# A change to a kernel

A Trainium2 kernel in raw Bass. Each change is traced through the code before it is run; then its result is given, and at the end why.

## The inputs

From the reference program:

~~~python
D_MODEL = 1024
BATCH = 1
SEQ = 512
DEPTH = 1
DEC_BATCH = 8
DEC_SEQ = 1
PAST_LEN = 1024
PAGE_SIZE = 128
MIX_WIDTH = D_MODEL
MLA_WIDTH = D_MODEL // 2
POOL_WIDTH = MIX_WIDTH - MLA_WIDTH
MLA_HEADS = 4
V_HEAD = MLA_WIDTH // MLA_HEADS
QK_NOPE = 128
QK_ROPE = 64
Q_LORA = 384
KV_LORA = 256
MLA_SCALE = (QK_NOPE + QK_ROPE) ** -0.5
Q_BLOCK = 128
POOL_WINDOWS = (2, 4, 8, 16)
POOL_GROUPS = len(POOL_WINDOWS)
POOL_GROUP_W = POOL_WIDTH // POOL_GROUPS
POOL_STATE = max(POOL_WINDOWS) - 1
N_MEM = 256
MEM_HEADS = 4
MEM_HEAD_DIM = D_MODEL // MEM_HEADS
MEM_SCALE = MEM_HEAD_DIM ** -0.5
D_FF = -(-8 * D_MODEL // (3 * 256)) * 256
IN_WIDTH = Q_LORA + KV_LORA + QK_ROPE + POOL_WIDTH
ROPE_THETA = 10000.0
EPS = 1e-6
kernel_name = "hymba_mla_pool_memxattn_step"
~~~

The reference program's inputs, by name, type and shape:

~~~text
x_prompt: float32 [1, 512, 1024]
x_sample: float32 [8, 1, 1024]
mem_prompt: float32 [1, 256, 1024]
cache_kv_latent: float32 [1, 80, 128, 256]
cache_k_rope: float32 [1, 80, 128, 64]
cache_pool: float32 [1, 8, 15, 512]
cache_mem_k: float32 [1, 8, 256, 4, 256]
cache_mem_v: float32 [1, 8, 256, 4, 256]
page_table: int32 [8, 8]
norm_mix: float32 [1, 1024]
w_in: float32 [1, 1024, 1216]
q_norm: float32 [1, 384]
w_uq: float32 [1, 384, 768]
kv_norm: float32 [1, 256]
w_uk: float32 [1, 256, 4, 128]
w_uv: float32 [1, 256, 4, 128]
w_pool: float32 [1, 4, 128, 128]
pool_scale: float32 [1, 512]
w_out: float32 [1, 1024, 1024]
norm_x: float32 [1, 1024]
mem_norm: float32 [1, 1024]
w_xq: float32 [1, 1024, 1024]
w_mk: float32 [1, 1024, 1024]
w_mv: float32 [1, 1024, 1024]
w_xo: float32 [1, 1024, 1024]
norm_ffn: float32 [1, 1024]
w_gate: float32 [1, 1024, 2816]
w_up: float32 [1, 1024, 2816]
w_down: float32 [1, 2816, 1024]
norm_final: float32 [1024]
~~~

## The kernel

This version passes the check below. Parts that the changes do not touch are left out, as marked.

~~~python
from contextlib import ExitStack
import numpy as np
import concourse.bass as bass
from concourse import mybir
F32 = mybir.dt.float32
F32R = mybir.dt.float32r
I32 = mybir.dt.int32
U32 = mybir.dt.uint32
ALU = mybir.AluOpType
ACT = mybir.ActivationFunctionType
AX = mybir.AxisListType.X
P = 128
D = 1024
KD = D // P
TP = 512
NB = 8
T = TP + NB
TH = T // 2
HALF = [(0, TH), (TH, T)]
PROMPT = [(0, TH), (TH, TP)]
NH = 4
QL, KVL, RP, PW = 384, 256, 64, 512
NOPE = 128
QH = NOPE + RP
# ... lines 25 to 33 left out
NST = 15
EPS = 1e-6
MLA_SCALE = float(QH) ** -0.5
MEM_SCALE = float(MD) ** -0.5
BIG = -3.0e38
G_MIX, G_X, G_FFN, G_FIN, G_MEM, G_PS, G_Q, G_KV = 0, 8, 16, 24, 32, 40, 44, 47
NG = 49
NC_CONST = 3 * P + 2 * T + 4 * 16 + 1 + NB
# ... lines 42 to 53 stand in the diff
S_MV = S_MK + KD
S_XQ = S_MV + KD
S_XO = S_XQ + KD
# ... lines 57 to 62 left out
        self.at = {k: n for n, k in enumerate(keys)}
# ... lines 64 to 68 left out
def bank_order():
    o = [("gain",), ("xs",)] + [("xt", c) for c in range(KD)] + [("cp",)] + [("wuk", h) for h in range(NH)]
    for m in range(10):
        o += [("in", m, f) for f in (0, 1)]
        if m == 1:
            o += [("ssq", "n1", f) for f in (0, 1)]
        if m == 3:
            o += [("rotk", f) for f in (0, 1)]
# ... lines 77 to 90 stand in the diff
        o += [("pt",) + us[n]]
        if n + 3 < len(us):
            o += [("s",) + us[n + 3]]
# ... lines 94 to 124 left out
    return o
def val_order():
    o = [("gT",), ("xs1",)] + [("x1", c) for c in range(KD)] + [("cpT",)]
# ... lines 128 to 141 stand in the diff
    o += [("negm",) + us[0], ("negm",) + us[1], ("rs",) + us[0]]
    for n in range(len(us)):
        o += [("rs",) + v for v in us[n + 1:n + 2]] + [("negm",) + v for v in us[n + 2:n + 3]]
# ... lines 145 to 162 left out
        if m in (5, 6):
            o += [("y", t, m - 5) for t in range(5)]
    o += [("ms", "nz"), ("z", 0), ("z", 1), ("yinv",)] + [("yout", t) for t in (0, 2, 4)]
# ... lines 166 to 184 stand in the diff
            o += [("pv", h - 1)]
    o += [("pv", NH - 1), ("ot",), ("uvs",)]
    for m in range(KD):
# ... lines 188 to 203 left out
ROOTS = ["n1", "nkv", "nq", "mem", "nx", "nf", "nz"]
# ... lines 205 to 215 left out
def build(nc, a, consts, outs):
    (y_p, y_s, o_kvp, o_krp, o_poolp, o_mk, o_mv, o_kvs, o_krs, o_pools) = outs
    BANK, VAL, SPLIT = Order(bank_order()), Order(val_order()), Order(split_order())
    ctx = ExitStack()
    with ctx:
        base = -(-nc.sbuf_base // 64) * 64
        RB = T * 4
# ... lines 223 to 228 left out
        def at(name, shape, dt, offset):
            return nc.alloc_sbuf_tensor_at(name, [P] + shape, dt, offset=offset)
# ... lines 231 to 236 left out
        ident = keep("ident", [P])
        perm = keep("perm", [P])
# ... lines 239 to 243 left out
        ones = keep("ones", [P])
# ... lines 245 to 249 left out
        acc = keep("acc", [T])
# ... lines 251 to 253 left out
        rq = keep("rq", [4 + NB])
        q_scale = keep("q_scale", [4])
        ident_r = at("ident_r", [P], F32R, o_tmp + 2560)
        mask_r = at("mask_r", [P], F32R, o_tmp + 3072)
        qls = keep("qls", [2, NB, NH])
# ... lines 259 to 271 left out
        a0 = take(16 * RB)
        A_hi = at("A_hi", [KD, T], F32R, a0)
        A_lo = at("A_lo", [KD, T], F32R, a0 + KD * RB)
# ... lines 275 to 279 left out
        cT = keep("cT", [2, T])
        kr = keep("kr", [T])
        cT_hi = keep("cT_hi", [2, TP], F32R)
        cT_lo = keep("cT_lo", [2, TP], F32R)
# ... lines 284 to 287 left out
        wukT = keep("wukT", [NH, KVL])
# ... lines 289 to 294 left out
        o_ring = take(20480)
        x_nat = at("x_nat", [5, D], F32, o_ring)
        up = at("up", [4, NST + T], F32, o_ring)
        ws1 = at("ws1", [NST + T], F32, o_ring + 8576)
        ws2 = at("ws2", [NST + T], F32, o_ring + 10720)
# ... lines 300 to 307 stand in the diff
        cq = at("cq", [3, T], F32, o_ol)
        qx = at("qx", [2, T], F32, o_ol)
        krx = at("krx", [T], F32, o_ol + 3 * RB)
        kn_hi = at("kn_hi", [NH, TP], F32R, b0)
        kn_lo = at("kn_lo", [NH, TP], F32R, b0 + 8192)
        qr = at("qr", [NH, T], F32R, b0 + 16384)
        o_b3 = b0 + 16384 + 4 * RB
        pm_hi = [A_hi[:, 4 + g, :] for g in range(4)]
        pm_lo = [A_lo[:, 4 + g, :] for g in range(4)]
# ... lines 317 to 325 stand in the diff
        q_by = q_diag[:, 0:NK * NB * G16].rearrange("p (x i h) -> p x i h", i=P // SQ, h=NH)
        place = keep("place", [P + SQ])
        o_pool = where["at"]
        cp_T = at("cp_T", [4, NB * NST], F32, o_pool)
        copies = at("copies", [P // SQ, P // SQ, SQ], F32, o_pool + TPP * RP * 4)
        CB, RPB = TPP * KVL * 4, TPP * RP * 4
# ... lines 332 to 339 left out
        S = at("S", [TPP, SQ], F32, o_s)
# ... lines 341 to 349 left out
        qs = at("qs", [NH, NB], F32, take(128))
# ... lines 351 to 395 left out
        def sem(name):
            return ctx.enter_context(nc.semaphore(name))
# ... lines 398 to 404 left out
        root = sem("root")
        sums = sem("sums")
        dve_step, act_step, gp_step = sem("dve_step"), sem("act_step"), sem("gp_step")
# ... lines 408 to 416 left out
        folded = sem("folded")
        q_zero = sem("q_zero")
        q_built = sem("q_built")
# ... lines 420 to 425 stand in the diff
        prob_scaled = sem("prob_scaled")
        pad_set = sem("pad_set")
        past_mixed = sem("past_mixed")
# ... lines 429 to 436 left out
        stored = sem("stored")
# ... lines 438 to 443 left out
        def gain(row):
            return gT[:, row:row + 1]
        def full(eng, key):
            n = BANK[key]
            eng.wait_ge(bank_full[n % RING], n // RING + 1)
            return ps[:, n % RING]
        own_frees = [0] * RING
        free_count = {}
        for n, key in enumerate(bank_order()):
# ... lines 453 to 455 left out
        def freed(eng, key):
            if key[0] in BY_LOW:
                eng.wait_ge(lo, SPLIT[key] + 1)
            elif key[0] in BY_VALUE:
                eng.wait_ge(val, VAL[BY_VALUE[key[0]](*key[1:])] + 1)
            elif key[0] == "sc":
                eng.wait_ge(part_set, key[1] + 1)
            else:
                eng.wait_ge(bank_free[BANK[key] % RING], free_count[key])
# ... lines 465 to 467 left out
        w_in, w_uq, w_uv = a["w_in"][0], a["w_uq"][0], a["w_uv"][0]
        def columns(w, c0, k0=0, k1=KD, n=P):
            return w[k0 * P:k1 * P, c0:c0 + n].rearrange("(k p) n -> p k n", p=P)
# ... lines 471 to 488 stand in the diff
            for m in range(KD):
                slot(KD, P, [(0, P, columns(a[name][0], m * P))])
        for j in range(NF):
            for name in ("w_gate", "w_up"):
                slot(KD, P, [(0, P, columns(a[name][0], j * P))])
# ... lines 494 to 501 left out
        def used(eng, s):
# ... lines 503 to 511 left out
            elif s >= S_XO:
                full(eng, ("xo", s - S_XO, 1))
            elif s >= S_XQ:
                full(eng, ("xq", s - S_XQ, 1))
            elif s >= S_MK:
# ... lines 517 to 523 stand in the diff
                full(eng, ("in", s - S_IN, 1))
        def pieces(s):
            n = slots[s][0] * slots[s][1]
            return [(0, n // 2), (n // 2, n)]
        def w(s, k, c0=0, n=P):
            o = k * slots[s][1] + c0
            return whi[:, s % SPL, o:o + n], wlo[:, s % SPL, o:o + n]
# ... lines 531 to 542 left out
        def _(sp):
# ... lines 544 to 565 left out
            sp.dma_start(wuk_raw[:, :, :], a["w_uk"][0].rearrange("(k p) h n -> p k (h n)", p=P)).then_inc(wuk_in, 16)
            sp.dma_start(cp_nat[0:NB * NST, :], a["cache_pool"][0].rearrange("b t c -> (b t) c")).then_inc(cp_in, 16)
# ... lines 568 to 570 left out
            for i in range(NPG):
                rows = slice(i * P // NPG, (i + 1) * P // NPG)
                sp.dma_start(page_ids[rows, :], a["page_table"][:, i:i + 1].rearrange("b o -> o b")
                             .to_broadcast([P // NPG, NB]), allow_slow_non_contiguous=True).then_inc(ids_in, 16)
            sp.dma_start(o_pools[0, :, 0:NST - 1, :], a["cache_pool"][0, :, 1:NST, :]).then_inc(stored, 16)
# ... lines 576 to 590 left out
            for s in range(S_XO + 2, NSLOT):
                load_w(s)
                if s == S_DOWN + 6:
                    full(sp, ("u", NF - 1, 1))
                    sp.dma_start(g_row[:, :], a["norm_final"].rearrange("(o d) -> o d", o=1).to_broadcast([P, D])).then_inc(g_row_in, 16)
# ... lines 596 to 598 left out
            sp.wait_ge(stored, 16 * 7)
# ... lines 600 to 602 left out
        def _(gp):
            steps, done = [0], [0]
            def step(ins):
                steps[0] += 1
                ins.then_inc(gp_step, 1)
                gp.wait_ge(gp_step, steps[0])
            gp.memset(ones[:, :], 1.0).then_inc(ones_set, 1)
            gp.wait_ge(ones_set, 1)
            def squares(norm, src, chunks, at_):
                prev = {"n1": None, "nkv": "n1", "nq": "nkv", "nx": "nq", "nf": "nx"}[norm]
                for c in range(chunks):
                    for f in (0, 1):
                        if norm == "n1":
                            gp.wait_ge(val, VAL["x1", c] + 1 if f == 0 else VAL["xs1",] + 1)
                        else:
                            gp.wait_ge(val, VAL[src, c, f] + 1)
                        if c == 0 and prev:
                            full(gp, ("ssq", prev) if prev == "nq" else ("ssq", prev, f))
                        c0, c1 = HALF[f]
                        x = at_(c)[:, c0:c1]
                        if c == 0:
                            step(gp.tensor_tensor(acc[:, c0:c1], x, x, ALU.mult))
                        else:
                            step(gp.tensor_tensor(sq[:, :], x, x, ALU.mult))
                            ins = gp.tensor_tensor(acc[:, c0:c1], acc[:, c0:c1], sq[:, :], ALU.add)
                            if c == chunks - 1:
                                ins.then_inc(sums, 1)
                                done[0] += 1
                                gp.wait_ge(sums, done[0])
                            else:
                                step(ins)
            squares("n1", "x1", KD, lambda c: xT[:, c, :])
            full(gp, ("in", 0, 0))
            gp.memset(up[:, :, 0:NST], 0.0).then_inc(pads_set, 1)
            gp.wait_ge(pads_set, 1)
            gp.memset(kl[RP:P, 0, :].bitcast(F32), 0.0).then_inc(pads_set, 1)
            gp.memset(kl[0:RP, 1, :].bitcast(F32), 0.0).then_inc(pads_set, 1)
            gp.wait_ge(pads_set, 3)
            gp.memset(q_diag[:, :], 0.0).then_inc(q_zero, 1)
            gp.wait_ge(q_zero, 1)
# ... lines 643 to 649 stand in the diff
                             ALU.mult, ALU.add).then_inc(rows_known, 1)
            gp.wait_ge(rows_known, 1)
            for n, g in enumerate((3, 2, 1, 0)):
                gp.wait_ge(val, VAL["up", g, 1] + 1)
                if n:
                    gp.wait_ge(val, VAL["pm", g + 1] + 1)
                src = up[:, g, :]
                width = NST + T
                for lvl in range(g + 1):
                    d = 1 << lvl
                    dst = (ws1, ws2)[(g - lvl) % 2]
                    ins = gp.tensor_tensor(dst[:, 2 * d - 1:width], src[:, 2 * d - 1:width], src[:, d - 1:width - d], ALU.add)
                    if lvl == g:
                        ins.then_inc(winsum, 1)
                        gp.wait_ge(winsum, n + 1)
# ... lines 665 to 670 stand in the diff
                if b == 0:
                    full(gp, ("qd",))
                    gp.wait_ge(own_set, 2)
                    gp.wait_ge(val, VAL["sprod",] + 1)
# ... lines 675 to 681 stand in the diff
                    n = src.shape[1]
                    gp.indirect_dma_start(dst.rearrange("p j r -> p (j r)") , None, src[:, :],
                                          bass.IndirectOffsetOnAxis(row_ids[:, :][:, b:b + 1], 0)).then_inc(c_in[b], 16)
            full(gp, ("sc", NB - 1))
            gp.memset(P_pad[:, :], 0.0).then_inc(pad_set, 1)
            squares("nx", "xo1", KD, lambda c: xT[:, c, :])
            for k in (0, 1):
                full(gp, ("qb", NB - 1, k))
            gp.memset(Pv_pad[:, :], 0.0).then_inc(vpad_set, 1)
            squares("nf", "xo2", KD, lambda c: xT[:, c, :])
        @block.scalar
        def _(act):
            splits = [0]
            def split_w(s):
                if s >= NSLOT:
                    return
                act.wait_ge(w_loaded[s % RAW], landed[s])
                if s >= SPL:
                    used(act, s - SPL)
                for c0, c1 in pieces(s):
                    act.activation(whi[:, s % SPL, c0:c1], wraw[:, s % RAW, c0:c1], ACT.Copy).then_inc(w_hi, 1)
            def high(key, dst, src, scale=1.0):
                assert SPLIT[key] == splits[0], key
                splits[0] += 1
                act.activation(dst, src, ACT.Copy, scale=scale).then_inc(hi, 1)
            def after(key):
                act.wait_ge(val, VAL[key] + 1)
            def stage(key, dst, src):
                frees(act.activation(dst, src, ACT.Copy), key)
            def roots(norm, t):
                after(("ms", norm) if norm in ("mem", "nq") else ("ms", norm, 1))
                act.activation(t, t, ACT.Sqrt).then_inc(root, 1)
# ... lines 714 to 726 left out
            act.activation(copies[:, :, :, :], ident[:, :].rearrange("p (k x) -> p k x", x=SQ).unsqueeze(2)
                           .to_broadcast([P, P // SQ, P // SQ, SQ]), ACT.Copy).then_inc(copies_made, 1)
            act.activation(ident_r[:, :], ident[:, :], ACT.Copy).then_inc(mask_made, 1)
            act.activation(mask_r[:, :], mask[:, :], ACT.Copy, scale=1e-8).then_inc(mask_made, 1)
            def gained(m):
                for f, (c0, c1) in enumerate(HALF):
                    after(("cq", m, f))
                    high(("cq", m, f), cqg_hi[:, m, c0:c1], cq[:, m, c0:c1], gain(G_Q + m))
            def pooled(g):
                after(("pm", g))
                high(("pm", g), pm_hi[g], pm[:, :])
            for m in range(10):
# ... lines 739 to 805 stand in the diff
                h, i = us[n]
                b = full(act, ("s", h, i))
                after(("negm", h, i))
                frees(act.activation(prob[i][:, :], b[:, 0:(i + 1) * P], ACT.Exp, bias=stat[:, 1, i:i + 1],
                                     scale=q_scale[:, i:i + 1], accum_out=stat[:, 2, i:i + 1]), ("s", h, i))
# ... lines 811 to 848 left out
            act.activation(srow[0:SQ, 8:9], srow[0:SQ, 7:8], ACT.Exp, bias=srow[0:SQ, 5:6], scale=MLA_SCALE).then_inc(s_exp, 1)
# ... lines 850 to 942 left out
            for m in range(KD):
                for part in range(3):
                    split_w(S_DOWN + 3 * m + part + 2)
                if m == 4:
                    act.activation(y_first[0:1, :], ones[0:1, 0:1], ACT.Sqrt).then_inc(root_ready, 1)
# ... lines 948 to 955 left out
            act.activation(y_rstd[:, :], y_rstd[:, :], ACT.Sqrt).then_inc(root, 1)
# ... lines 957 to 963 left out
        def _(dve):
            steps, splits, vals = [0], [0], [0]
            def step(ins):
                steps[0] += 1
                ins.then_inc(dve_step, 1)
                dve.wait_ge(dve_step, steps[0])
            def value(key, ins):
                assert VAL[key] == vals[0], key
                vals[0] += 1
                ins.then_inc(val, 1)
# ... lines 974 to 983 left out
            def low(key, dst, src, high, g=None):
                assert SPLIT[key] == splits[0], key
                splits[0] += 1
                dve.wait_ge(hi, SPLIT[key] + 1)
                rest(dst, src, high, g).then_inc(lo, 1)
            def split_w(s):
                if s >= NSLOT:
                    return
                for i, (c0, c1) in enumerate(pieces(s)):
                    dve.wait_ge(w_hi, 2 * s + i + 1)
                    rest(wlo[:, s % SPL, c0:c1], wraw[:, s % RAW, c0:c1], whi[:, s % SPL, c0:c1]).then_inc(w_lo, 1)
            def inverse_rms(norm, width, dst):
                for f, (c0, c1) in enumerate(HALF):
                    b = full(dve, ("ssq", norm, f))
                    value(("ms", norm, f), dve.tensor_scalar(dst[:, c0:c1], b[:, 0:TH], 1.0 / width, EPS, ALU.mult, ALU.add))
                dve.wait_ge(root, ROOTS.index(norm) + 1)
# ... lines 1000 to 1014 left out
            dve.tensor_reduce(fold[:, :], ident[:, :].rearrange("p (g x) -> p x g", x=SQ), AX, ALU.add).then_inc(fold_set, 1)
            ins = dve.tensor_copy(gT[:, 0:NG], full(dve, ("gain",))[:, 0:NG])
# ... lines 1017 to 1043 left out
            def evicted(m):
                key = IN_TILES[m]
                for f, (c0, c1) in enumerate(HALF):
                    if key[0] == "cq":
                        dst = cq[:, key[1], c0:c1]
                    elif key[0] == "ckv":
                        dst = cT[:, key[1], c0:c1]
                    elif key[0] == "krx":
                        dst = krx[:, c0:c1]
                    else:
                        dst = up[:, key[1], NST + c0:NST + c1]
                    scaled(("in", m, f), dst, rstd, f, in_value(m, f))
            def gained(m):
                for f, (c0, c1) in enumerate(HALF):
                    low(("cq", m, f), cqg_lo[:, m, c0:c1], cq[:, m, c0:c1], cqg_hi[:, m, c0:c1], gain(G_Q + m))
            def pooled(g, n):
                win = WINDOWS[g]
                x, ws = up[:, g, NST:NST + T], ws1[:, NST:NST + T]
                dve.wait_ge(winsum, n + 1)
                settle()
                own(("up", g, 1))
                step(dve.scalar_tensor_tensor(pm[:, 0:TP], ws[:, 0:TP], 1.0 / win, x[:, 0:TP], ALU.mult, ALU.subtract))
                c = slice(0, win - 1)
                step(dve.tensor_tensor(ps_[:, 1:3, :].rearrange("p a b -> p (a b)")[:, c], ws[:, c], rcnt[:, g, c], ALU.mult))
                dve.tensor_tensor(pm[:, c], ps_[:, 1:3, :].rearrange("p a b -> p (a b)")[:, c], x[:, c], ALU.subtract)
                old = cp_T[:, g, :].rearrange("p (b t) -> p b t", b=NB)[:, :, NST - win + 1:NST]
                step(dve.tensor_reduce(ps_[:, 0, :], old, AX, ALU.add))
                step(dve.tensor_tensor(ps_[:, 0, :], ps_[:, 0, :], x[:, TP:T], ALU.add))
                value(("pm", g), dve.scalar_tensor_tensor(pm[:, TP:T], ps_[:, 0, :], 1.0 / win, x[:, TP:T], ALU.mult, ALU.subtract))
                low(("pm", g), pm_lo[g], pm[:, :], pm_hi[g])
            for m in range(10):
                split_w(S_IN + m + 2)
# ... lines 1076 to 1084 stand in the diff
                    dve.wait_ge(pads_set, 3)
                    for f, (c0, c1) in enumerate(PROMPT):
# ... lines 1087 to 1098 stand in the diff
                        for r in (0, 1):
                            value(("c", r, f), dve.scalar_tensor_tensor(cT[:, r, c0:c1], cT[:, r, c0:c1], gain(G_KV + r),
                                                                        rstd_kv[:, c0:c1], ALU.mult, ALU.mult))
# ... lines 1102 to 1131 stand in the diff
                    rope(qx[:, g, :], qx[:, g, :], ("rotq", g, f), f, ("qr", g, f))
                own(("qr", g, 1))
                for h in (0, 1):
                    dve.tensor_tensor(qrs[0:RP, :, 2 * g + h], qx[RP * h:RP * h + RP, g, TP:T], rq[RP * h:RP * h + RP, 4:4 + NB],
                                      ALU.mult).then_inc(qrs_set, 1)
                for f, (c0, c1) in enumerate(PROMPT):
# ... lines 1138 to 1148 stand in the diff
            dve.wait_ge(qrs_set, NH)
            def over_heads(x):
                return x.unsqueeze(2).to_broadcast([P, NB, NH])
            dve.tensor_tensor(cols[:, 0], qls[:, 0], over_heads(cT[:, 0, TP:T]), ALU.mult)
            dve.tensor_tensor(cols[:, 1], qls[:, 1], over_heads(cT[:, 1, TP:T]), ALU.mult)
            step(dve.tensor_tensor(cols[:, 2], qrs[:, :, :], over_heads(kr[:, TP:T]), ALU.mult))
            step(dve.tensor_tensor(cols[:, 0], cols[:, 0], cols[:, 1], ALU.add))
            value(("sprod",), dve.tensor_tensor(cols[:, 0], cols[:, 0], cols[:, 2], ALU.add))
            for r in (0, 1):
                dve.tensor_copy(own_c[:, r], over_heads(cT[:, r, TP:T])).then_inc(own_set, 1)
            dve.wait_ge(q_zero, 2)
# ... lines 1160 to 1167 stand in the diff
                h, i = us[n]
                b = full(dve, ("s", h, i))
                settle()
                step(dve.reduce_max(stat[:, 0, i:i + 1], b[:, 0:(i + 1) * P], AX))
                value(("negm", h, i), dve.tensor_scalar(stat[:, 1, i:i + 1], stat[:, 0, i:i + 1], q_scale[:, i:i + 1], -1.0,
                                                        ALU.mult, ALU.mult))
            def normalise(n):
# ... lines 1175 to 1178 left out
                else:
                    step(dve.reciprocal(stat[:, 3, i:i + 1], stat[:, 2, i:i + 1]))
                    value(("rs", h, i), dve.tensor_scalar(prob[i][:, :], prob[i][:, :], stat[:, 3, i:i + 1], None, ALU.mult))
            def attended(h):
                dve.wait_ge(pv_done, h + 1)
                low(("pv", h), A_lo[:, h, 0:TP], accO, A_hi[:, h, 0:TP])
# ... lines 1185 to 1191 stand in the diff
                if n + 2 < len(us):
                    maxes(n + 2)
                b = full(dve, ("pt", h, i))
                low(("pt", h, i), PT_lo[i][:, :, :], b[:, 0:(i + 1) * P].rearrange("p (j q) -> p j q", j=i + 1), PT_hi[i][:, :, :])
# ... lines 1196 to 1260 left out
            for m in range(KD):
# ... lines 1262 to 1266 left out
                if m == 1:
                    dve.wait_ge(mem_sq, 2)
                    value(("ms", "mem"), dve.tensor_scalar(mem_ss[:, 2:4], mem_ss[:, 0:2], 1.0 / D, EPS, ALU.mult, ALU.add))
                    dve.wait_ge(root, ROOTS.index("mem") + 1)
# ... lines 1271 to 1290 left out
            for m in range(KD):
# ... lines 1292 to 1297 left out
                dve.tensor_copy(qcs[:, m, :], tmp[:, 2 * (m % 2) + 1, TH - NB:TH]).then_inc(qcs_set, 1)
# ... lines 1299 to 1392 left out
            value(("ms", "nz"), dve.tensor_scalar(y_rstd[:, :], y_rstd[:, :], 1.0 / D, EPS, ALU.mult, ALU.add))
# ... lines 1394 to 1398 left out
            dve.wait_ge(root, ROOTS.index("nz") + 1)
# ... lines 1400 to 1406 left out
        def _(pe):
            uses, order = [0], bank_order()
            def out(key):
                n = BANK[key]
                assert n == uses[0], key
                uses[0] += 1
                if n >= RING:
                    freed(pe, order[n - RING])
                return ps[:, n % RING]
            def filled(ins, key):
                ins.then_inc(bank_full[BANK[key] % RING], 1)
            def after(key):
                pe.wait_ge(val, VAL[key] + 1)
            def split(key):
                pe.wait_ge(lo, SPLIT[key] + 1)
            def weights(s):
                pe.wait_ge(w_lo, 2 * (s + 1))
            def mm3(dst, left, right, first, last):
                pe.matmul(dst, left[0], right[0], start=first, stop=False)
                pe.matmul(dst, left[0], right[1], start=False, stop=False)
                return pe.matmul(dst, left[1], right[0], start=False, stop=last)
# ... lines 1428 to 1433 left out
            def sum_squares(norm, order):
                for f, (c0, c1) in enumerate(HALF):
                    pe.wait_ge(sums, 2 * order + f + 1)
# ... lines 1437 to 1465 left out
            for m in range(10):
# ... lines 1467 to 1471 left out
                if m == 3:
                    for f, (c0, c1) in enumerate(HALF):
                        after(("krx", f))
                        filled(pe.matmul(out(("rotk", f))[:, 0:TH], perm[:, :], krx[:, c0:c1], start=True, stop=True), ("rotk", f))
# ... lines 1476 to 1486 stand in the diff
                    for f, (c0, c1) in enumerate(HALF):
                        if p == 0 and i == 0:
# ... lines 1489 to 1549 stand in the diff
            pe.wait_ge(copies_made, 1)
            n = NB * NH
# ... lines 1552 to 1578 left out
            us = units()
# ... lines 1580 to 1822 left out
def constants():
    f = np.float32
    perm = np.zeros((P, P), f)
# ... lines 1826 to 1858 left out
~~~

## The check

Each version is built for the chip and then run in the instruction-level simulator with its race detector on. The run must end, and the outputs must be finite and agree with the reference within bounds. A version can fail by a data race, a semaphore race, a deadlock, NaN or inf, wrong values, a read of memory that it has not written, or a refusal by the build. The simulator fills memory that was never written with NaN and refuses most reads of bytes that still belong to an earlier tile.

## Change 1, to the kernel above

~~~diff
--- before.py
+++ after.py
@@ -42,12 +42,12 @@
 SQ = 32
 RAW, SPL = 2, 3
 RING = 7
-IN_TILES = [("ckv", 0), ("ckv", 1), ("krx",), ("cq", 0), ("cq", 1), ("cq", 2), ("up", 3), ("up", 2), ("up", 1), ("up", 0)]
+IN_TILES = [("ckv", 0), ("ckv", 1), ("krx",), ("up", 3), ("up", 2), ("up", 1), ("up", 0), ("cq", 0), ("cq", 1), ("cq", 2)]
 S_IN = 0
-S_UQ = S_IN + 10
-S_UK = S_UQ + 3
+S_UK = S_IN + 10
 S_POOL = S_UK + 1
-S_UV = S_POOL + 1
+S_UQ = S_POOL + 1
+S_UV = S_UQ + 3
 S_UVS = S_UV + 1
 S_OUT = S_UVS + 1
 S_MK = S_OUT + KD
@@ -77,14 +77,17 @@
         if m == 4:
             o += [("ssq", "nkv", f) for f in (0, 1)]
         if m == 7:
-            o += [("ssq", "nq")]
+            o += [("ct", t) for t in range(4)] + [("kt",), ("smp",)]
+        if m == 8:
+            o += [("us",), ("ut",)]
+    o += [("kn", h) for h in range(NH)]
+    o += [("py", g, f) for g in (3, 2, 1, 0) for f in (0, 1)]
     o += [("un", h, f) for h in range(NH) for f in (0, 1)]
     o += [("ur", p, f) for p in (0, 1) for f in (0, 1)]
-    o += [("kn", h) for h in range(NH)]
+    o += [("ssq", "nq")]
+    o += [("v", t) for t in range(4)]
     o += [("rotq", g, f) for g in (0, 1) for f in (0, 1)]
-    o += [("py", g, f) for g in (3, 2, 1, 0) for f in (0, 1)]
-    o += [("ct", t) for t in range(4)] + [("kt",), ("smp",), ("us",), ("ut",), ("qls",)]
-    o += [("v", t) for t in range(4)] + [("qd",)]
+    o += [("qls",), ("qd",)]
     us = units()
     o += [("s",) + u for u in us[0:3]] + [("snew",)]
     for n in range(len(us)):
@@ -128,14 +131,15 @@
     o += [("ms", "n1", f) for f in (0, 1)]
     o += [("ckv", r, f) for r in (0, 1) for f in (0, 1)]
     o += [("krx", f) for f in (0, 1)]
-    o += [("cq", m, f) for m in (0, 1) for f in (0, 1)]
+    o += [("up", g, f) for g in (3, 2) for f in (0, 1)]
     o += [("kr", f) for f in (0, 1)]
+    o += [("up", 1, f) for f in (0, 1)]
+    o += [("ms", "nkv", f) for f in (0, 1)] + [("c", r, f) for f in (0, 1) for r in (0, 1)]
+    o += [("pm", 3)] + [("up", 0, f) for f in (0, 1)] + [("pm", 2)]
+    o += [("cq", 0, f) for f in (0, 1)] + [("pm", 1)]
+    o += [("cq", 1, f) for f in (0, 1)] + [("pm", 0)]
     o += [("cq", 2, f) for f in (0, 1)]
-    o += [("ms", "nkv", f) for f in (0, 1)] + [("c", r, f) for f in (0, 1) for r in (0, 1)]
-    o += [("up", g, f) for g in (3, 2, 1) for f in (0, 1)]
-    o += [("ms", "nq"), ("rq",), ("pm", 3)]
-    o += [("up", 0, f) for f in (0, 1)] + [("pm", 2)]
-    o += [("qs", 0), ("pm", 1), ("qs", 1), ("pm", 0), ("qs", 2), ("qs", 3)]
+    o += [("ms", "nq"), ("rq",), ("qs",)]
     o += [("qr", p, f) for p in (0, 1) for f in (0, 1)]
     o += [("qls",), ("sprod",)]
     us = units()
@@ -166,19 +170,15 @@
     return o
 def split_order():
     o = [("x1", c) for c in range(KD)] + [("xs1",)]
-    o += [("cq", m, f) for m in (0, 1) for f in (0, 1)]
     o += [("kr", f) for f in (0, 1)]
-    o += [("cq", 2, f) for f in (0, 1)]
     o += [("c", r, f) for f in (0, 1) for r in (0, 1)]
-    o += [("pm", 3), ("pm", 2)]
-    for h in range(NH):
-        o += [("un", h, f) for f in (0, 1)]
-        if h < 2:
-            o += [("pm", 1 - h)]
+    o += [("pm", 3), ("pm", 2), ("pm", 1)] + [("cq", 0, f) for f in (0, 1)]
+    o += [("pm", 0)] + [("cq", m, f) for m in (1, 2) for f in (0, 1)]
     o += [("kn", h) for h in range(NH)]
+    o += [("py", g, f) for g in (3, 2, 1, 0) for f in (0, 1)]
+    o += [("un", h, f) for h in range(NH) for f in (0, 1)]
+    o += [("v", t) for t in range(4)]
     o += [("qr", g, f) for g in (0, 1) for f in (0, 1)]
-    o += [("py", g, f) for g in (3, 2, 1, 0) for f in (0, 1)]
-    o += [("v", t) for t in range(4)]
     for h, i in units():
         o += [("pt", h, i)]
         if i == 0 and h:
@@ -300,8 +300,6 @@
         pm = at("pm", [T], F32, o_ring + 12864)
         v_hi = at("v_hi", [4, PW], F32R, o_ring)
         v_lo = at("v_lo", [4, PW], F32R, o_ring + 8192)
-        us_nat = at("us_nat", [PW], F32, o_ring + 16384)
-        ut_nat = at("ut_nat", [PW], F32, o_ring + 18432)
         prob = [at(f"prob{i}", [(i + 1) * P], F32, o) for i, o in
                 enumerate((o_tmp + 1024, o_tmp + 1536, o_ring + 16384, o_ring + 17920))]
         o_ol = take(4 * RB)
@@ -317,9 +315,11 @@
         wuk_raw = at("wuk_raw", [2, NH * NOPE], F32, a0)
         gains = at("gains", [P], F32, a0 + 4096)
         cp_nat = at("cp_nat", [PW], F32, a0 + 4096 + 512)
-        c_nat = at("c_nat", [4, KVL], F32, o_b3)
-        kr_nat = at("kr_nat", [4, RP], F32, o_b3 + 4096)
-        smp_nat = at("smp_nat", [KVL + RP], F32, o_b3 + 5120)
+        c_nat = at("c_nat", [4, KVL], F32, a0 + KD * RB)
+        kr_nat = at("kr_nat", [4, RP], F32, a0 + KD * RB + 4096)
+        smp_nat = at("smp_nat", [KVL + RP], F32, a0 + KD * RB + 5120)
+        us_nat = at("us_nat", [PW], F32, a0)
+        ut_nat = at("ut_nat", [PW], F32, a0 + 2048)
         NK = (KVL + RP) // SQ
         G16 = (P // SQ) * NH
         q_diag = keep("q_diag", [NK * NB * G16 + G16])
@@ -420,6 +420,7 @@
         wuk_turned = sem("wuk_turned")
         mask_made = sem("mask_made")
         qrs_set = sem("qrs_set")
+        qs_raw = sem("qs_raw")
         copies_made = sem("copies_made")
         pv_done = sem("pv_done")
         inv_made = sem("inv_made")
@@ -471,18 +472,18 @@
         slots = []
         def slot(k, n, parts):
             slots.append((k, n, parts))
-        in_cols = [384, 512, None, 0, 128, 256, 1088, 960, 832, 704]
+        in_cols = [384, 512, None, 1088, 960, 832, 704, 0, 128, 256]
         for c0 in in_cols:
             if c0 is None:
                 r0 = QL + KVL
                 slot(KD, P, [(0, RP, columns(w_in, r0, n=RP)), (RP, RP, columns(w_in, r0, n=RP))])
             else:
                 slot(KD, P, [(0, P, columns(w_in, c0))])
+        slot(2, PW, [(0, PW, a["w_uk"][0].rearrange("(k p) h n -> p k (h n)", p=P))])
+        slot(4, P, [(0, P, a["w_pool"][0].rearrange("g c d -> c g d"))])
         for h0 in (0, 2):
             slot(KQ, 2 * P, [(P * i, P, columns(w_uq, (h0 + i) * QH, 0, KQ)) for i in (0, 1)])
         slot(KQ, 2 * P, [(RP * i, RP, columns(w_uq, i * QH + NOPE, 0, KQ, RP)) for i in range(NH)])
-        slot(2, PW, [(0, PW, a["w_uk"][0].rearrange("(k p) h n -> p k (h n)", p=P))])
-        slot(4, P, [(0, P, a["w_pool"][0].rearrange("g c d -> c g d"))])
         for _ in range(2):
             slot(2, PW, [(0, PW, w_uv.rearrange("(k p) h v -> p k (h v)", p=P))])
         for name in ("w_out", "w_mk", "w_mv", "w_xq", "w_xo"):
@@ -517,7 +518,7 @@
                 full(eng, ("mm", s - S_MK))
             elif s >= S_OUT:
                 full(eng, ("o", s - S_OUT, 1))
-            elif s >= S_UQ:
+            elif s >= S_UK:
                 full(eng, {S_UQ: ("un", 1, 1), S_UQ + 1: ("un", 3, 1), S_UQ + 2: ("ur", 1, 1), S_UK: ("kn", NH - 1),
                            S_POOL: ("py", 0, 1), S_UV: ("v", 3), S_UVS: ("uvs",)}[s])
             else:
@@ -643,7 +644,6 @@
             gp.memset(place[:, :], 0.0).then_inc(q_zero, 1)
             gp.wait_ge(q_zero, 2)
             squares("nkv", "ckv", 2, lambda c: cT[:, c, :])
-            squares("nq", "cq", 3, lambda c: cq[:, c, :])
             gp.wait_ge(ids_in, 16 * NPG)
             gp.wait_ge(rope_in, 16 * 3)
             gp.tensor_scalar(row_ids[:, :], page_ids[:, :], float(PAGE // TPP), row_in_page[:, 0:1],
@@ -665,6 +665,7 @@
                     else:
                         step(ins)
                     src = dst
+            squares("nq", "cq", 3, lambda c: cq[:, c, :])
             c_rows = a["cache_kv_latent"][0].rearrange("n (p j) r -> (n p) (j r)", j=TPP)
             r_rows = a["cache_k_rope"][0].rearrange("n (p j) r -> (n p) (j r)", j=TPP)
             for b in range(NB):
@@ -675,7 +676,7 @@
                 elif b == 2:
                     gp.wait_ge(lo, SPLIT["qr", 1, 1] + 1)
                 elif b == 3:
-                    gp.wait_ge(stored, 16 * 7)
+                    full(gp, ("in", 9, 1))
                 elif b == 5:
                     gp.wait_ge(pv_done, NH)
                 for dst, src in ((past_c[b], c_rows), (past_r[b], r_rows)):
@@ -739,67 +740,71 @@
                 split_w(S_IN + m + 2)
                 if m == 1:
                     roots("n1", rstd[:, :])
-                if m in (3, 4):
-                    gained(m - 3)
                 if m == 4:
                     for f, (c0, c1) in enumerate(PROMPT):
                         after(("kr", f))
                         high(("kr", f), kk[:, c0:c1], kr[:, c0:c1])
                 if m == 5:
-                    gained(2)
                     roots("nkv", rstd_kv[:, :])
                     for f, (c0, c1) in enumerate(PROMPT):
                         for r in (0, 1):
                             after(("c", r, f))
                             high(("c", r, f), cT_hi[:, r, c0:c1], cT[:, r, c0:c1])
+                    pooled(3)
+                if m == 6:
+                    pooled(2)
+                if m == 7:
+                    pooled(1)
                 if m == 8:
-                    roots("nq", rq[:, :])
-                    pooled(3)
+                    gained(0)
+                    for t in range(4):
+                        stage(("ct", t), c_nat[:, t, :], full(act, ("ct", t))[:, 0:KVL])
+                    stage(("kt",), kr_nat[:, :, :], full(act, ("kt",))[:, 0:4 * RP].rearrange("p (t r) -> p t r", t=4))
+                    stage(("smp",), smp_nat[0:NB, :], full(act, ("smp",))[0:NB, 0:KVL + RP])
+                    freed(act, ("ct", 3))
+                    act.dma_start(o_kvp[0, 0].rearrange("(t p) r -> p t r", p=P), c_nat[:, :, :]).then_inc(stored, 16)
+                    freed(act, ("kt",))
+                    act.dma_start(o_krp[0, 0].rearrange("(t p) r -> p t r", p=P), kr_nat[:, :, :]).then_inc(stored, 16)
+                    freed(act, ("smp",))
+                    act.dma_start(o_kvs[0].rearrange("b t r -> (b t) r"), smp_nat[0:NB, 0:KVL]).then_inc(stored, 16)
+                    act.dma_start(o_krs[0].rearrange("b t r -> (b t) r"), smp_nat[0:NB, KVL:KVL + RP]).then_inc(stored, 16)
+                    pooled(0)
                 if m == 9:
-                    pooled(2)
+                    gained(1)
+                    stage(("us",), us_nat[0:NB, :], full(act, ("us",))[0:NB, :])
+                    stage(("ut",), ut_nat[0:NST, :], full(act, ("ut",))[0:NST, :])
+                    freed(act, ("us",))
+                    act.dma_start(o_pools[0, :, NST - 1, :], us_nat[0:NB, :]).then_inc(stored, 16)
+                    freed(act, ("ut",))
+                    act.dma_start(o_poolp[0, 0], ut_nat[0:NST, :]).then_inc(stored, 16)
+            split_w(S_UQ)
+            gained(2)
             for h in range(NH):
-                if h % 2 == 0:
-                    split_w(S_UQ + h // 2 + 2)
+                high(("kn", h), kn_hi[:, h, :], full(act, ("kn", h)))
+            split_w(S_UQ + 1)
+            for g in (3, 2, 1, 0):
+                for f, (c0, c1) in enumerate(HALF):
+                    high(("py", g, f), A_hi[:, 4 + g, c0:c1], full(act, ("py", g, f))[:, 0:TH], gain(G_PS + g))
+            split_w(S_UQ + 2)
+            act.wait_ge(stored, 16 * 7)
+            for h in range(NH):
+                if h == 2:
+                    split_w(S_UV)
                 for f, (c0, c1) in enumerate(PROMPT):
                     high(("un", h, f), A_hi[:, h, c0:c1], full(act, ("un", h, f))[:, 0:c1 - c0])
-                if h < 2:
-                    pooled(1 - h)
-            split_w(S_POOL)
+            split_w(S_UVS)
             for p in (0, 1):
                 for f, (c0, c1) in enumerate(HALF):
                     stage(("ur", p, f), qx[:, p, c0:c1], full(act, ("ur", p, f))[:, 0:TH])
-            split_w(S_UV)
-            for h in range(NH):
-                high(("kn", h), kn_hi[:, h, :], full(act, ("kn", h)))
-            split_w(S_UVS)
+            split_w(S_OUT)
+            roots("nq", rq[:, :])
+            for t in range(4):
+                high(("v", t), v_hi[:, t, :], full(act, ("v", t)))
             for g in (0, 1):
                 for f, (c0, c1) in enumerate(PROMPT):
                     after(("qr", g, f))
                     act.activation(qr[0:RP, 2 * g, c0:c1], qx[0:RP, g, c0:c1], ACT.Copy)
                     high(("qr", g, f), qr[RP:P, 2 * g + 1, c0:c1], qx[RP:P, g, c0:c1])
-            for g in (3, 2, 1, 0):
-                for f, (c0, c1) in enumerate(HALF):
-                    high(("py", g, f), A_hi[:, 4 + g, c0:c1], full(act, ("py", g, f))[:, 0:TH], gain(G_PS + g))
-            split_w(S_OUT)
-            for t in range(4):
-                stage(("ct", t), c_nat[:, t, :], full(act, ("ct", t))[:, 0:KVL])
-            stage(("kt",), kr_nat[:, :, :], full(act, ("kt",))[:, 0:4 * RP].rearrange("p (t r) -> p t r", t=4))
-            stage(("smp",), smp_nat[0:NB, :], full(act, ("smp",))[0:NB, 0:KVL + RP])
-            stage(("us",), us_nat[0:NB, :], full(act, ("us",))[0:NB, :])
-            stage(("ut",), ut_nat[0:NST, :], full(act, ("ut",))[0:NST, :])
-            freed(act, ("ct", 3))
-            act.dma_start(o_kvp[0, 0].rearrange("(t p) r -> p t r", p=P), c_nat[:, :, :]).then_inc(stored, 16)
-            freed(act, ("kt",))
-            act.dma_start(o_krp[0, 0].rearrange("(t p) r -> p t r", p=P), kr_nat[:, :, :]).then_inc(stored, 16)
-            freed(act, ("smp",))
-            act.dma_start(o_kvs[0].rearrange("b t r -> (b t) r"), smp_nat[0:NB, 0:KVL]).then_inc(stored, 16)
-            act.dma_start(o_krs[0].rearrange("b t r -> (b t) r"), smp_nat[0:NB, KVL:KVL + RP]).then_inc(stored, 16)
-            freed(act, ("us",))
-            act.dma_start(o_pools[0, :, NST - 1, :], us_nat[0:NB, :]).then_inc(stored, 16)
-            freed(act, ("ut",))
-            act.dma_start(o_poolp[0, 0], ut_nat[0:NST, :]).then_inc(stored, 16)
-            for t in range(4):
-                high(("v", t), v_hi[:, t, :], full(act, ("v", t)))
             split_w(S_OUT + 1)
             us = units()
             def exps(n):
@@ -1076,9 +1081,9 @@
                 if m == 1:
                     inverse_rms("n1", D, rstd)
                     evicted(0)
+                if m:
+                    evicted(m)
                 if m == 4:
-                    evicted(4)
-                    gained(1)
                     dve.wait_ge(rope_in, 48)
                     for f, (c0, c1) in enumerate(PROMPT):
                         rope(krx, kr, ("rotk", f), f, ("kr", f))
@@ -1087,12 +1092,7 @@
                         dve.wait_ge(hi, SPLIT["kr", f] + 1)
                         rest(kl[0:RP, 0, c0:c1], kr[0:RP, c0:c1], kk[0:RP, c0:c1])
                         low(("kr", f), kl[RP:P, 1, c0:c1], kr[RP:P, c0:c1], kk[RP:P, c0:c1])
-                elif m:
-                    evicted(m)
-                if m == 3:
-                    gained(0)
                 if m == 5:
-                    gained(2)
                     inverse_rms("nkv", KVL, rstd_kv)
                     settle()
                     for f, (c0, c1) in enumerate(HALF):
@@ -1102,30 +1102,43 @@
                     for f, (c0, c1) in enumerate(PROMPT):
                         for r in (0, 1):
                             low(("c", r, f), cT_lo[:, r, c0:c1], cT[:, r, c0:c1], cT_hi[:, r, c0:c1])
-                if m == 8:
-                    value(("ms", "nq"), dve.tensor_scalar(rq[:, :], full(dve, ("ssq", "nq"))[:, 0:4 + NB], 1.0 / QL, EPS, ALU.mult, ALU.add))
-                    dve.wait_ge(root, ROOTS.index("nq") + 1)
-                    step(dve.reciprocal(rq[:, :], rq[:, :]))
-                    value(("rq",), dve.tensor_scalar(q_scale[:, :], rq[:, 0:4], MLA_SCALE, None, ALU.mult))
                     pooled(3, 0)
+                if m in (6, 7, 8):
+                    if m == 8:
+                        gained(0)
+                    pooled(8 - m, m - 5)
                 if m == 9:
-                    pooled(2, 1)
+                    gained(1)
+            split_w(S_UQ)
+            gained(2)
             for h in range(NH):
-                if h % 2 == 0:
-                    split_w(S_UQ + h // 2 + 2)
+                low(("kn", h), kn_lo[:, h, :], full(dve, ("kn", h)), kn_hi[:, h, :])
+            split_w(S_UQ + 1)
+            for g in (3, 2, 1, 0):
+                for f, (c0, c1) in enumerate(HALF):
+                    low(("py", g, f), A_lo[:, 4 + g, c0:c1], full(dve, ("py", g, f))[:, 0:TH], A_hi[:, 4 + g, c0:c1],
+                        gain(G_PS + g))
+            split_w(S_UQ + 2)
+            dve.wait_ge(stored, 16 * 7)
+            for h in range(NH):
+                if h == 2:
+                    split_w(S_UV)
                 for f, (c0, c1) in enumerate(PROMPT):
                     b = full(dve, ("un", h, f))
                     if f:
                         dve.wait_ge(hi, SPLIT["un", h, f] + 1)
-                        value(("qs", h), dve.tensor_tensor(qs[:, h, :], b[:, TH - NB:TH], rq[:, 4:4 + NB], ALU.mult))
+                        dve.tensor_copy(qs[:, h, :], b[:, TH - NB:TH]).then_inc(qs_raw, 1)
                     low(("un", h, f), A_lo[:, h, c0:c1], b[:, 0:c1 - c0], A_hi[:, h, c0:c1])
-                if h < 2:
-                    pooled(1 - h, 2 + h)
-            split_w(S_POOL)
-            split_w(S_UV)
-            for h in range(NH):
-                low(("kn", h), kn_lo[:, h, :], full(dve, ("kn", h)), kn_hi[:, h, :])
             split_w(S_UVS)
+            split_w(S_OUT)
+            value(("ms", "nq"), dve.tensor_scalar(rq[:, :], full(dve, ("ssq", "nq"))[:, 0:4 + NB], 1.0 / QL, EPS, ALU.mult, ALU.add))
+            dve.wait_ge(root, ROOTS.index("nq") + 1)
+            step(dve.reciprocal(rq[:, :], rq[:, :]))
+            value(("rq",), dve.tensor_scalar(q_scale[:, :], rq[:, 0:4], MLA_SCALE, None, ALU.mult))
+            dve.wait_ge(qs_raw, NH)
+            value(("qs",), dve.tensor_tensor(qs[:, :, :], qs[:, :, :], rq[:, 4:4 + NB].unsqueeze(1).to_broadcast([P, NH, NB]), ALU.mult))
+            for t in range(4):
+                low(("v", t), v_lo[:, t, :], full(dve, ("v", t)), v_hi[:, t, :])
             for g in (0, 1):
                 for f in (0, 1):
                     freed(dve, ("ur", g, f))
@@ -1138,11 +1151,6 @@
                     dve.wait_ge(hi, SPLIT["qr", g, f] + 1)
                     rest(qr[RP:P, 2 * g, c0:c1], qx[0:RP, g, c0:c1], qr[0:RP, 2 * g, c0:c1])
                     low(("qr", g, f), qr[0:RP, 2 * g + 1, c0:c1], qx[RP:P, g, c0:c1], qr[RP:P, 2 * g + 1, c0:c1])
-            for g in (3, 2, 1, 0):
-                for f, (c0, c1) in enumerate(HALF):
-                    low(("py", g, f), A_lo[:, 4 + g, c0:c1], full(dve, ("py", g, f))[:, 0:TH], A_hi[:, 4 + g, c0:c1],
-                        gain(G_PS + g))
-            split_w(S_OUT)
             ins = dve.tensor_copy(qls[:, :, :, :], full(dve, ("qls",))[:, 0:2 * NH * NB].rearrange("p (r b h) -> p r b h", r=2, h=NH))
             value(("qls",), ins)
             own(("qls",))
@@ -1160,8 +1168,6 @@
             dve.wait_ge(fold_set, 1)
             dve.tensor_copy(place[:, SQ - NH:SQ - NH + P].rearrange("p (i x) -> p i x", x=SQ)[:, :, 0:NH],
                             fold[:, 0:G16].rearrange("p (i h) -> p i h", h=NH)).then_inc(fold_set, 1)
-            for t in range(4):
-                low(("v", t), v_lo[:, t, :], full(dve, ("v", t)), v_hi[:, t, :])
             split_w(S_OUT + 1)
             us = units()
             def maxes(n):
@@ -1185,7 +1191,6 @@
             maxes(0)
             maxes(1)
             normalise(0)
-            dve.wait_ge(stored, 16 * 7)
             for n, (h, i) in enumerate(us):
                 if n + 1 < len(us):
                     normalise(n + 1)
@@ -1476,11 +1481,44 @@
                 if m == 4:
                     sum_squares("nkv", 1)
                 if m == 7:
-                    b = out(("ssq", "nq"))
-                    pe.wait_ge(sums, 2 * 2 + 2)
+                    after(("c", 1, 1))
                     for t in range(4):
-                        pe.matmul(b[:, t:t + 1], acc[:, t * P:(t + 1) * P], ones[:, 0:1], start=True, stop=True)
-                    filled(pe.matmul(b[:, 4:4 + NB], ones[:, :], acc[:, TP:T], start=True, stop=True), ("ssq", "nq"))
+                        b = out(("ct", t))
+                        for r in (0, 1):
+                            ins = pe.transpose(b[:, r * P:(r + 1) * P], cT[:, r, t * P:(t + 1) * P], ident[:, :])
+                        filled(ins, ("ct", t))
+                    b = out(("kt",))
+                    for t in range(4):
+                        ins = pe.transpose(b[:, t * RP:(t + 1) * RP], kr[0:RP, t * P:(t + 1) * P], ident[0:RP, 0:RP])
+                    filled(ins, ("kt",))
+                    b = out(("smp",))
+                    for r in (0, 1):
+                        pe.transpose(b[0:NB, r * P:(r + 1) * P], cT[:, r, TP:T], ident[:, :])
+                    filled(pe.transpose(b[0:NB, KVL:KVL + RP], kr[0:RP, TP:T], ident[0:RP, 0:RP]), ("smp",))
+                if m == 8:
+                    after(("up", 0, 1))
+                    b = out(("us",))
+                    for g in range(4):
+                        ins = pe.transpose(b[0:NB, g * P:(g + 1) * P], up[:, g, NST + TP:NST + T], ident[:, :])
+                    filled(ins, ("us",))
+                    b = out(("ut",))
+                    for g in range(4):
+                        ins = pe.transpose(b[0:NST, g * P:(g + 1) * P], up[:, g, TP:NST + TP], ident[:, :])
+                    filled(ins, ("ut",))
+            weights(S_UK)
+            split(("c", 1, 1))
+            for h in range(NH):
+                b = out(("kn", h))
+                for r in (0, 1):
+                    ins = mm3(b, w(S_UK, r, h * P), (cT_hi[:, r, :], cT_lo[:, r, :]), r == 0, r == 1)
+                filled(ins, ("kn", h))
+            weights(S_POOL)
+            for g in (3, 2, 1, 0):
+                split(("pm", g))
+                for f, (c0, c1) in enumerate(HALF):
+                    key = ("py", g, f)
+                    ins = mm3(out(key)[:, 0:TH], w(S_POOL, g), (pm_hi[g][:, c0:c1], pm_lo[g][:, c0:c1]), True, True)
+                    filled(ins, key)
             for p, (s, key) in enumerate(((S_UQ, "un"), (S_UQ + 1, "un"), (S_UQ + 2, "ur"))):
                 weights(s)
                 for i in (0, 1):
@@ -1489,61 +1527,31 @@
                             split(("cq", 2, f))
                         ins = tile((key, 2 * p + i if p < 2 else i, f), s,
                                    [(cqg_hi[:, k, c0:c1], cqg_lo[:, k, c0:c1]) for k in range(KQ)], c0=i * P)
-            weights(S_UK)
-            split(("c", 1, 1))
-            for h in range(NH):
-                b = out(("kn", h))
-                for r in (0, 1):
-                    ins = mm3(b, w(S_UK, r, h * P), (cT_hi[:, r, :], cT_lo[:, r, :]), r == 0, r == 1)
-                filled(ins, ("kn", h))
-            for g in (0, 1):
-                for f, (c0, c1) in enumerate(HALF):
-                    freed(pe, ("ur", g, f))
-                    filled(pe.matmul(out(("rotq", g, f))[:, 0:TH], perm[:, :], qx[:, g, c0:c1], start=True, stop=True),
-                           ("rotq", g, f))
-            weights(S_POOL)
-            for g in (3, 2, 1, 0):
-                split(("pm", g))
-                for f, (c0, c1) in enumerate(HALF):
-                    key = ("py", g, f)
-                    ins = mm3(out(key)[:, 0:TH], w(S_POOL, g), (pm_hi[g][:, c0:c1], pm_lo[g][:, c0:c1]), True, True)
-                    filled(ins, key)
+            b = out(("ssq", "nq"))
+            pe.wait_ge(sums, 2 * 2 + 2)
             for t in range(4):
-                b = out(("ct", t))
-                for r in (0, 1):
-                    ins = pe.transpose(b[:, r * P:(r + 1) * P], cT[:, r, t * P:(t + 1) * P], ident[:, :])
-                filled(ins, ("ct", t))
-            b = out(("kt",))
-            for t in range(4):
-                ins = pe.transpose(b[:, t * RP:(t + 1) * RP], kr[0:RP, t * P:(t + 1) * P], ident[0:RP, 0:RP])
-            filled(ins, ("kt",))
-            b = out(("smp",))
-            for r in (0, 1):
-                pe.transpose(b[0:NB, r * P:(r + 1) * P], cT[:, r, TP:T], ident[:, :])
-            filled(pe.transpose(b[0:NB, KVL:KVL + RP], kr[0:RP, TP:T], ident[0:RP, 0:RP]), ("smp",))
-            b = out(("us",))
-            for g in range(4):
-                ins = pe.transpose(b[0:NB, g * P:(g + 1) * P], up[:, g, NST + TP:NST + T], ident[:, :])
-            filled(ins, ("us",))
-            b = out(("ut",))
-            for g in range(4):
-                ins = pe.transpose(b[0:NST, g * P:(g + 1) * P], up[:, g, TP:NST + TP], ident[:, :])
-            filled(ins, ("ut",))
-            b = out(("qls",))
-            for h in range(NH):
-                freed(pe, ("wuk", h))
-            after(("qs", NH - 1))
-            by_sample = b[:, 0:2 * NB * NH].rearrange("p (r b h) -> p r b h", r=2, h=NH)
-            for r in (0, 1):
-                for h in range(NH):
-                    ins = pe.matmul(by_sample[:, r, :, h], wukT[:, h, r * P:(r + 1) * P], qs[:, h, :], start=True, stop=True)
-            filled(ins, ("qls",))
+                pe.matmul(b[:, t:t + 1], acc[:, t * P:(t + 1) * P], ones[:, 0:1], start=True, stop=True)
+            filled(pe.matmul(b[:, 4:4 + NB], ones[:, :], acc[:, TP:T], start=True, stop=True), ("ssq", "nq"))
             weights(S_UV)
             for t in range(4):
                 b = out(("v", t))
                 for r in (0, 1):
                     ins = mm3(b, (cT_hi[:, r, t * P:(t + 1) * P], cT_lo[:, r, t * P:(t + 1) * P]), w(S_UV, r, 0, PW), r == 0, r == 1)
                 filled(ins, ("v", t))
+            for g in (0, 1):
+                for f, (c0, c1) in enumerate(HALF):
+                    freed(pe, ("ur", g, f))
+                    filled(pe.matmul(out(("rotq", g, f))[:, 0:TH], perm[:, :], qx[:, g, c0:c1], start=True, stop=True),
+                           ("rotq", g, f))
+            b = out(("qls",))
+            for h in range(NH):
+                freed(pe, ("wuk", h))
+            after(("qs",))
+            by_sample = b[:, 0:2 * NB * NH].rearrange("p (r b h) -> p r b h", r=2, h=NH)
+            for r in (0, 1):
+                for h in range(NH):
+                    ins = pe.matmul(by_sample[:, r, :, h], wukT[:, h, r * P:(r + 1) * P], qs[:, h, :], start=True, stop=True)
+            filled(ins, ("qls",))
             b = out(("qd",))
             after(("qls",))
             pe.wait_ge(qrs_set, NH)
~~~

### Trace

1. The hunks in order.
 - `IN_TILES`, `S_*`: pool tiles move before cq tiles; S_UK=10, S_POOL=11, S_UQ=12..14, S_UV=15, S_UVS=16, S_OUT=17.
 - `bank_order`: ct/kt/smp after tile 7, us/ut after tile 8, then kn, py, un, ur, ssq nq, v, rotq, qls, qd.
 - `val_order`, `split_order`: matching reorders; one `("qs",)` replaces four.
 - Addresses: c_nat, kr_nat, smp_nat, us_nat, ut_nat move into the A area.
 - `qs_raw`: a new semaphore. `in_cols`, `slot`, `used`: follow the new numbering.
 - GpSimd: `squares("nq", ...)` moves behind the window sums; the b == 3 wait becomes `full(gp, ("in", 9, 1))`.
 - Scalar, vector and tensor programs: reordered to match; `stored` is waited before un.

2. Does the vector engine's `value` order match? Tiles run m=1: ckv 0 and 1; m=2: krx; m=3: up 3; m=4: up 2, then kr; m=5: up 1, ms nkv, c, pm 3; m=6: up 0, pm 2; m=7: cq 0, pm 1; m=8: cq 1, pm 0; m=9: cq 2; later ms nq, rq, qs. The list reads the same, so the assert in `value` holds.

3. Split order: the scalar engine issues kr, c, pm 3, pm 2, pm 1, cq 0 (m=8 `gained(0)`), pm 0, cq 1 (m=9), cq 2, kn, py, un, v, qr. The vector engine issues the same sequence, with `gained(0)` before `pooled(0, 3)` at m=8. Both asserts hold.

4. Could banks deadlock around tiles 7 to 9? With RING = 7 the sequence is in7_0, in7_1, ct0..ct3, kt, smp, in8_0, in8_1, us, ut, in9_0, in9_1, kn0. smp needs in7_0 free and in8_0 needs in7_1, both evicted by the vector engine at m=7. in8_1 needs ct0, freed by the scalar engine at m=8 after `gained(0)`, which needs only cq 0 from m=7. in9_1 needs kt and kn0 needs smp, both staged at m=8. The vector engine's m=8 eviction waits on in8, which depends on nothing later. No cycle appears.

5. Weight slots: `split_w(S_UQ)` asks `used(9)`, the full of in 9; `split_w(S_UQ + 1)` asks `used(10)`, kn 3; `split_w(S_UQ + 2)` asks py 0; `split_w(S_UV)` at h == 2 asks un 1 1; `split_w(S_UVS)` asks un 3 1; `split_w(S_OUT)` asks ur 1 1. Each precedes its need on the tensor queue. On both engines the calls come in the same order, so `2 * s + i + 1` counts agree.

6. GpSimd against the window sums: n=0 needs up 3, n=1 needs pm 3, n=2 pm 2, n=3 up 0 and pm 1. The vector `pooled(3, 0)` waits winsum 1 and `pooled(0, 3)` waits winsum 4. All are reachable. `squares("nq", ...)` remains third, so sums reaches 6, which is `2 * 2 + 2`.

7. The new addresses. RB = 2080. us_nat and ut_nat occupy a0..a0+4096, below A_hi chunk 4 at 8320; c_nat, kr_nat and smp_nat occupy 6400 bytes from A_lo, below pm_lo at 8320. Does un overwrite them while a store still reads? `act.wait_ge(stored, 16 * 7)` and `dve.wait_ge(stored, 16 * 7)` stand before the first write to chunks 0..3. The o_pools store plus six scalar stores give seven increments of 16, and the full count means all data landed, as the Trainium skill states on its DMA page. That closes.

8. qs: the four copies raise qs_raw to 4; `dve.wait_ge(qs_raw, NH)` precedes the multiply, whose rq comes from a waited `step`. The operand is broadcast over NH in SBUF, shape [P, 4, 8]. The tensor engine waits `after(("qs",))`. That is sound.

9. v_hi lies on up, v_lo on the end of up and on ws1, ws2 and pm. v comes after ur on the tensor queue, hence after py, hence after `split(("pm", g))` for every g; us and ut are earlier on that queue. The readers of up are finished. Where the cqg tiles and the split x lie is left out, so kn_hi at b0 being written sooner cannot be judged.

10. Does the moved `squares("nq", ...)` still protect cq? The lines are `cq = at("cq", [3, T], F32, o_ol)` and `qx = at("qx", [2, T], F32, o_ol)`: qx covers bytes 0..4160, exactly cq chunks 0 and 1. The writer of qx is scalar's `stage(("ur", p, f), qx[:, p, c0:c1], full(act, ("ur", p, f))[:, 0:TH])`. The readers of cq are scalar and vector `gained`, and GpSimd's `x = at_(c)[:, c0:c1]`.

11. Readers one at a time. Scalar's reads are earlier on its own queue, and its `hi` increments, which vector's `low` waits for, put them in the same chain that covers vector's. Vector's are covered: the tensor engine waits `split(("cq", 2, f))` before un, and ur follows. For GpSimd, completion is published by sums (5 and 6) and by gp_step, which only GpSimd itself waits on in the printed lines.

12. Who waits sums 6? `pe.wait_ge(sums, 2 * 2 + 2)`. In the old order `("ssq","nq")` came before un, so a full ur bank implied GpSimd was done with cq. In the new tensor program that wait stands after the whole un/ur loop. Thus bank_full for ur 0 0 says nothing about sums.

13. Is there another chain from GpSimd to the scalar stage? Between `gained(2)` and stage ur the scalar engine waits on fulls of kn, py, un, ur, on w_loaded and on stored. py needs pm 0, which needs winsum 4; but winsum 4 is incremented before `squares("nq", ...)` starts, so it does not order those squares. The ring reuse for ur (n−7 is py or un) is freed by lo. stored counts DMAs of c, kr and up data, none from GpSimd's nq work. `roots("nq", ...)` comes after both ur stages. No printed edge orders the reads of cq 0 and 1 before the qx writes.

14. The vector engine's rope on qx follows rotq, which is after ssq nq on the tensor queue, so those writes are ordered. The unordered pair is only GpSimd read of cq[:, 0..1] against scalar write of qx[:, 0..1].

15. b == 3 wait: the gather loop already waited `full(gp, ("qd",))` at b == 0, which follows un and thereby the stored waits. This is harmless.

16. Weighing: no deadlock or assert failure was found, and shapes are legal. The fault is an ordering lost by moving ssq nq behind ur: GpSimd's reads of cq and the scalar engine's staging into qx share bytes with nothing between them. If GpSimd lags, values would be wrong as well, but the unordered pair exists on every schedule and a race detector should report it first. The forecast is a data race.

Verdict before the run: it fails with a data race (chance of passing: 9 in 100).

### Result

The version failed with a data race.

~~~text
RaceCondition: Single-core race (core 0)
WRITE(qx_115) without proper synchronization with prior op READ(cq_114) which is Pool instruction #59, but this WRITE is only synchronized with Pool instructions through #58.
Prior Instruction I-669 :  PL TensorTensor wait:S[bank_full1]>=5 out=[dt.float32@acc_62_set:[[520, 128], [1, 260]]] in=[dt.float32@cq_114_set:[[1560, 128], [1, 260]], dt.float32@cq_114_set:[[1560, 128], [1, 260]]] op=AluOpType.mult  update:S[gp_step]++1
Current Instruction I-1120 : ACT Activation wait:S[bank_full6]>=10 out=[dt.float32@qx_115_set:[[1040, 128], [1, 260]]] in=[dt.float32@ps_set+3072:[[4096, 128], [1, 260]], 0, 1, 0] func=ActivationFunctionType.Copy  update:S[bank_free6]++1
~~~

## Trying a fix

Steps 10 to 13 found this: Pool #59, I-669, is the first `squares("nq", ...)` product, reading chunk 0, half 0 of cq_114; Activation I-1120 stages ur 0 0 into qx_115. Synchronization through #58 stops one short. Scalar needs `sums` at 6 before staging.

~~~diff
--- before.py
+++ after.py
@@ -794,4 +794,5 @@
                     high(("un", h, f), A_hi[:, h, c0:c1], full(act, ("un", h, f))[:, 0:c1 - c0])
             split_w(S_UVS)
+            act.wait_ge(sums, 2 * 2 + 2)
             for p in (0, 1):
                 for f, (c0, c1) in enumerate(HALF):
~~~

GpSimd waits for every product's `step` before the sums that raise `sums` to 5 and 6, so a count of 6 covers all its reads of cq. Those squares need values and banks from before ur, so no cycle forms. Later increments follow the counted ones on GpSimd. The remaining risk is a second race hidden behind this one, likely where tiles with left-out addresses share bytes, since many programs were reordered. Chance of passing: 80 in 100.

The patched version passed the check.

The run confirms the cause, and the patch cures the fault in the simulator; it was not run on a chip. It gives up the overlap of the ur staging with Pool's nq squares. The count of 6 also covers chunk 2 of `cq`, which `qx` does not touch, so the try's "needs `sums` at 6" asks for more than the fault does. `squares` takes the chunks in its outer loop and waits for each product, so both halves of chunks 0 and 1 are read before the half 0 add of chunk 2 raises `sums` to 5; a wait for 5 would order those reads, untested. Moving the `sums` wait back ahead of ur on the tensor queue would mend it too, untested.

## Why change 1 failed

The rule comes from the code and the message: a write must be ordered behind every earlier read of the same bytes. In the passing kernel the tensor queue's `pe.wait_ge(sums, 2 * 2 + 2)` stood ahead of un and ur and supplied that order for `qx`. A chip would be exposed too: the Trainium skill's architecture page says engines run in parallel and unsynchronised access is a real hazard.

The trace in hindsight. Steps 10 to 13 decided it. Recounting agrees on the sums values 5 and 6, the 4160 bytes of `qx`, the 8320 offset, the seven stores and the slot dependencies of step 5.

One detail in step 13 is off: "n−7 is py or un". The ur entries of `bank_order` are 69 to 72, so n−7 is 62 to 65, all un and none py; the conclusion stands.

Step 9 left the placement of cqg and the split x open because those lines are not printed. The patched version passes with only the new wait added, so that doubt, and the deadlock and order checks, are settled for the simulator. No second fault showed.

To carry over. When a reordering moves a semaphore wait later on one engine's queue, list the buffers whose reuse, on that engine or another, was ordered only through that wait, including buffers that share an offset under two names, and find a new edge for each reuse that no longer follows the wait.
